# A change to a kernel

A Trainium2 kernel in Tile. Each change is traced through the code before it is run; then its result is given, and at the end why.

## The inputs

From the reference program:

~~~python
D_MODEL = 1024
BATCH = 1
SEQ = 256
DEPTH = 2
N_MIXERS = 2
POOL_WINDOWS = (2, 4, 8, 16)
N_POOL_GROUPS = len(POOL_WINDOWS)
POOL_GROUP_DIM = D_MODEL // N_POOL_GROUPS
HEAD_DIM = 64
N_HEADS = D_MODEL // HEAD_DIM
DIL_CONFIGS = ((128, 1), (512, 4), (2048, 16))
N_DIL_GROUPS = len(DIL_CONFIGS)
ATTN_WIDTH = N_HEADS * HEAD_DIM
QKV_WIDTH = N_DIL_GROUPS * 3 * ATTN_WIDTH
D_FF = 2816
MACARON_WEIGHT = 0.5
ALPHA = (2.0 * DEPTH) ** 0.25
BETA = (8.0 * DEPTH) ** -0.25
LN_EPS = 1e-5
MASK_VALUE = -1e30
kernel_name = "hybrid_pool_dilated_attn_macaron_deepnorm"
_drawn_inputs = setup_inputs
def setup_inputs(seed: int = 0) -> dict:
    key = jax.random.key(seed)
    ks = jax.random.split(key, 16)
    n_pool = (DEPTH + 1) // 2
    n_attn = DEPTH // 2
    f32 = jnp.float32
    def nrm(k, shape, scale):
        return jax.random.normal(k, shape, f32) * scale
    return {
        "x": jax.random.normal(ks[0], (BATCH, SEQ, D_MODEL), f32),
        "ffn1_w_gate": nrm(ks[1], (DEPTH, D_MODEL, D_FF), D_MODEL ** -0.5),
        "ffn1_w_up": nrm(ks[2], (DEPTH, D_MODEL, D_FF), D_MODEL ** -0.5),
        "ffn1_w_down": nrm(ks[3], (DEPTH, D_FF, D_MODEL), BETA * D_FF ** -0.5),
        "ffn2_w_gate": nrm(ks[4], (DEPTH, D_MODEL, D_FF), D_MODEL ** -0.5),
        "ffn2_w_up": nrm(ks[5], (DEPTH, D_MODEL, D_FF), D_MODEL ** -0.5),
        "ffn2_w_down": nrm(ks[6], (DEPTH, D_FF, D_MODEL), BETA * D_FF ** -0.5),
        "ln_gain": 1.0 + nrm(ks[7], (DEPTH, 3, D_MODEL), 0.02),
        "ln_bias": nrm(ks[8], (DEPTH, 3, D_MODEL), 0.02),
        "pool_w_in": nrm(ks[9], (n_pool, D_MODEL, D_MODEL), D_MODEL ** -0.5),
        "pool_w_group": nrm(ks[10], (n_pool, N_POOL_GROUPS, POOL_GROUP_DIM, POOL_GROUP_DIM),
                            POOL_GROUP_DIM ** -0.5),
        "pool_scale": 1.0 + nrm(ks[11], (n_pool, D_MODEL), 0.1),
        "pool_w_out": nrm(ks[12], (n_pool, D_MODEL, D_MODEL), BETA * D_MODEL ** -0.5),
        "attn_w_qkv": nrm(ks[13], (n_attn, D_MODEL, QKV_WIDTH), D_MODEL ** -0.5),
        "attn_w_out": nrm(ks[14], (n_attn, ATTN_WIDTH, D_MODEL), BETA * ATTN_WIDTH ** -0.5),
    }
def setup_inputs(seed=0):
    import zlib
    import numpy as np
    out = dict(_drawn_inputs(seed))
    spreads = {}
    factors = {}
    for name, (base, spread) in spreads.items():
        noise = np.random.default_rng([zlib.crc32(name.encode()), seed]).standard_normal(out[name].shape)
        drawn = base * np.exp(spread * noise) if base else spread * noise
        out[name] = jnp.asarray(drawn.astype(out[name].dtype))
    for name, factor in factors.items():
        out[name] = (out[name] * factor).astype(out[name].dtype)
    return out
~~~

## The kernel

This version passes the check below. Parts that the changes do not touch are left out, as marked.

~~~python
import math
from contextlib import ExitStack, contextmanager
import numpy as np
import concourse.bass as bass
import concourse.tile as tile
from concourse import mybir
from concourse._compat import with_exitstack
F32 = mybir.dt.float32
F32R = mybir.dt.float32r
AF = mybir.ActivationFunctionType
ALU = mybir.AluOpType
AX = mybir.AxisListType
PSUM = bass.MemoryType.PSUM
P = 128
D = 1024
S = 256
DEPTH = 2
KT = D // P
D_FF = 2816
NFF = D_FF // P
# ... lines 21 to 26 left out
LN_EPS = 1e-5
QSCALE = HEAD_DIM ** -0.5
FAR = 1e31
HALVES = (slice(0, 64), slice(64, 128))
# ... lines 31 to 55 stand in the diff
        self.kind, self.tile, self.free = kind, tile_, 0.0
# ... lines 57 to 90 stand in the diff
        j.at += 1
        self.free[engine] = start + us
        j.ready = start + us + 0.08
        if j.done:
            self.jobs.remove(j)
# ... lines 96 to 117 stand in the diff
    def _load(self, r):
        u, half = self.units[self.loads // 2], self.loads % 2
        n = u.n // 2
        start = max(r.free, self.free["sp"])
        self.nc.sync.dma_start(out=r.tile[:, :n], in_=u.src[:, half * n:(half + 1) * n])
        self.free["sp"] = start + 0.1
        self.dma = max(self.dma, start) + self.DMA_US * n / 1024
        self.landed[self.loads] = self.dma + self.LANDING_US
        self.raw_of[self.loads] = r
        r.free = None
        self.loads += 1
    def _cast(self, u, half, slot, start):
        if half == 0:
            u.slot, slot.free = slot, None
        n = u.n // 2
        raw = self.raw_of[self.casts].tile
        self.nc.scalar.copy(out=slot.tile[:, 0, half * n:(half + 1) * n], in_=raw[:, :n])
        self.free["act"] = start + self.us("act", n)
        self.cast_end[self.casts] = self.free["act"] + 0.08
        self.casts += 1
    def _sub(self, u, half, start):
        n = u.n // 2
        s = slice(half * n, (half + 1) * n)
        r = self.raw_of.pop(self.subs)
        self.nc.vector.tensor_tensor(out=u.slot.tile[:, 1, s], in0=r.tile[:, :n],
                                     in1=u.slot.tile[:, 0, s].bitcast(F32), op=ALU.subtract)
        self.free["dve"] = start + self.us("dve", n)
        r.free = u.end[half] = self.free["dve"] + 0.08
        self.subs += 1
    @staticmethod
    def us(engine, n):
        return 0.18 + n * 0.00085 if engine == "act" else 0.16 + n * 0.00104
    def act(self, n, fn):
        return ("act", self.us("act", n), fn)
# ... lines 152 to 174 stand in the diff
        return both[:, 0, :u.n], both[:, 1, :u.n]
    def release(self, u):
        u.slot.free = self.pe + self.LAG
    def product(self, us, fn):
# ... lines 179 to 184 stand in the diff
            for t in kept:
                self.until(lambda t=t: t.free is not None)
                pool.remove(t)
# ... lines 188 to 194 stand in the diff
    wpool = ctx.enter_context(tc.tile_pool(name="wpool", bufs=1))
    xpool = ctx.enter_context(tc.tile_pool(name="xpool", bufs=1))
# ... lines 197 to 203 stand in the diff
            self.tile = psum.tile([P, 512], F32, name=name)
            self.readers = []
    rings = dict(acc=[Bank(f"acc{n}") for n in range(4)], mm=[Bank(f"mm{n}") for n in range(2)],
                 tr=[Bank(f"tr{n}") for n in range(2)])
    def bank(tag):
        ring = rings[tag]
        b = ring.pop(0)
        ring.append(b)
        need(*b.readers)
        b.readers = []
        return b
# ... lines 215 to 218 left out
    def raws(pool, name, n, last=None):
        made = [Slot("raw", pool.tile([P, 1024], F32, name=f"{name}{k}")) for k in range(n)]
        for r in made:
            r.last = None if last is None else 2 * q.units.index(last) + 1
# ... lines 223 to 229 left out
    gb = lnpool.tile([P, 2, D], F32, name="gb")
    ys = [lnpool.tile([P, D], F32, name=f"y{n}") for n in range(2)]
    xs = xpool.tile([P, KT, 2 * S], F32R, name="xT")
    xh, xl = xs[:, :, :S], xs[:, :, S:]
    def split(hi, lo, src, n, scale=None):
        if scale is None:
            return [act(n, lambda: nc.scalar.copy(out=hi, in_=src)),
                    dve(n, lambda: nc.vector.tensor_tensor(out=lo, in0=src, in1=hi.bitcast(F32), op=ALU.subtract))]
# ... lines 238 to 246 stand in the diff
            nc.tensor.matmul(o, lhsT=ll, rhs=rh, start=False, stop=last)
        product(us, trace)
    def mm_wide(o, w, k, first, last):
        wh, wl = w
        def trace():
            nc.tensor.matmul(o, lhsT=wh, rhs=xs[:, k], start=first, stop=False)
            nc.tensor.matmul(o[:, S:], lhsT=wl, rhs=xh[:, k], start=False, stop=last)
# ... lines 254 to 257 left out
    def ln_params(i):
        nc.sync.dma_start(out=gb, in_=ln_p[i:i + 1].broadcast_to([P, 2, D]))
    def transpose_x(y, done, tt, b):
        ts = slice(tt * P, (tt + 1) * P)
        bs = slice(b * 4, (b + 1) * 4)
        k_ = bank("tr")
        need(done)
        tr = k_.tile.rearrange("p (k t) -> p k t", k=4)
        for k in range(4):
            c = b * 4 + k
            product(0.109, lambda: nc.tensor.transpose(tr[:, k, :], y[:, c * P:(c + 1) * P], ident))
        k_.readers.append(job(*split(xh[:, bs, ts], xl[:, bs, ts], tr, 512)))
        return k_.readers[-1]
    class LayerNorm:
        def __init__(self, y, weight, n_least):
            self.y, self.weight, self.least = y, weight, n_least
            self.stats = small.tile([P, 4, 6], F32, tag="stats", name="stats", bufs=2)
            self.pieces, self.jobs, self.at = [], [], 0
        def piece(self, b, n):
            y, weight, least, stats, a = self.y, self.weight, self.least, self.stats, b.tile[:, :n]
            s = slice(self.at, self.at + n)
            self.pieces.append(s)
            self.at = s.stop
            b.readers.append(job(dve(n, lambda: nc.vector.scalar_tensor_tensor(
                out=y[:, s], in0=y[:, s], scalar=ALPHA / weight, in1=a, op0=ALU.mult, op1=ALU.add))))
            self.jobs.append(job(*[dve(least, lambda c=c: nc.vector.bn_stats(out=stats[:, c // least, :],
                                                                              in_=y[:, c:c + least]))
                                   for c in range(s.start, s.stop, least)], after=[b.readers[-1]]))
        def end(self):
# ... lines 287 to 290 left out
            first = job(dve(50, lambda: nc.vector.bn_aggr(out=mv, in_=stats[:, :D // least])),
                        dve(1, lambda: nc.vector.tensor_scalar_add(ve, mv[:, 1:2], LN_EPS / weight ** 2)),
                        after=self.jobs)
            power = job(("pool", 0.97, lambda: nc.gpsimd.tensor_tensor(out=rstd, in0=ve, in1=neg_half, op=ALU.pow)),
                        after=[first])
            centred = []
            for s in self.pieces:
                centred.append(job(dve(s.stop - s.start + 60, lambda s=s: nc.vector.scalar_tensor_tensor(
                    out=y[:, s], in0=y[:, s], scalar=mv[:, 0:1], in1=gb[:, 0, s],
                    op0=ALU.subtract, op1=ALU.mult)), after=[first]))
            done = []
            for s in self.pieces:
                done.append(job(dve(s.stop - s.start + 60, lambda s=s: nc.vector.scalar_tensor_tensor(
                    out=y[:, s], in0=y[:, s], scalar=rstd, in1=gb[:, 1, s],
                    op0=ALU.mult, op1=ALU.add)), after=[power, *centred]))
            return done
    def finish(steps, weight, at):
        done = []
        x0 = []
        for tt in range(2):
            ln = LayerNorm(ys[tt], weight, 512)
            for n, b in enumerate(steps(tt)):
                if b is not None:
                    ln.piece(b, 512)
                if tt:
                    for half in range(2):
                        if n == at[half]:
                            x0.append(transpose_x(ys[0], done[0][half], 0, half))
            done.append(ln.end())
        return x0, [lambda b=b: transpose_x(ys[1], done[1][b], 1, b) for b in range(2)]
    def finish_last(steps, weight):
        for tt in range(2):
            ln = LayerNorm(ys[tt], weight, 512 if tt == 0 else 256)
            for b in steps(tt):
                if b is not None:
                    ln.piece(*b)
            for s, done in zip(ln.pieces, ln.end()):
                need(done)
                nc.sync.dma_start(out=out[tt * P:(tt + 1) * P, s], in_=ys[tt][:, s])
# ... lines 330 to 336 stand in the diff
        ahead = len(listed)
        listed += dn[:ahead // 2]
        for f in range(ahead, NFF):
            listed.append(gu[f])
# ... lines 341 to 343 left out
    def ffn(i, n_ln, x0, second, gu, dn, hpool):
        first, last = i == 0, i == 3
        n_major = 0 if first else N_TOKEN_MAJOR
        hT, ready = {}, {}
        n_places = N_HELD + 1
# ... lines 349 to 352 left out
        if n_major:
# ... lines 354 to 357 left out
            hmT = []
            for f in range(n_major):
                hT[f] = (hmh[:, f], hml[:, f])
            def major(tt, f):
                ts = slice(tt * P, (tt + 1) * P)
                b = bank("mm")
                ps = b.tile
# ... lines 365 to 371 stand in the diff
                    act(P, lambda: nc.scalar.activation(out=o, in_=ps[:, :P], func=AF.Silu)),
                    dve(P, lambda: nc.vector.tensor_tensor(out=o, in0=o, in1=ps[:, P:2 * P], op=ALU.mult))))
                hm_done[tt].append(b.readers[-1])
                if tt:
                    q.release(gu[f])
            def major_T(tt):
                b = bank("tr")
                tr = b.tile[:, :n_major * P]
                need(*hm_done[tt])
                for f in range(n_major):
                    fs = slice(f * P, (f + 1) * P)
                    product(0.109, lambda: nc.tensor.transpose(tr[:, fs], hm[tt][:, fs], ident))
                ts = slice(tt * P, (tt + 1) * P)
                b.readers.append(job(*split(hmh[:, :, ts], hml[:, :, ts],
                                            tr.rearrange("p (f t) -> p f t", f=n_major), n_major * P)))
                hmT.append(b.readers[-1])
            need(*x0)
# ... lines 389 to 392 left out
            need(*x1)
# ... lines 394 to 397 left out
        acc = [[bank("acc") for _ in range(2)] for _ in range(2)]
        cuts = [[512, 512], [512, 512]]
        if last:
            acc[1].append(rings["tr"][0])
            cuts[1] = [512, 256, 256]
        def down(f, tt, j):
            if j == len(acc[tt]) - 1 and tt == 1 and last and f == 0:
                need(*acc[tt][j].readers)
                acc[tt][j].readers = []
            need(ready.get(f))
            hh, hl = hT[f]
            wh, wl = q.need_unit(dn[f // 2])
# ... lines 410 to 416 stand in the diff
        done = 0
        for f in range(n_major, NFF):
            if first and f == 0:
                wh, wl = load_first()
            else:
                q.need_unit(gu[f], 1)
                wh, wl = gu[f].slot.tile[:, 0], gu[f].slot.tile[:, 1]
            whv = wh.rearrange("p (k m n) -> p k m n", k=KT, m=2)
            wlv = wl.rearrange("p (k m n) -> p k m n", k=KT, m=2)
# ... lines 426 to 432 stand in the diff
                        mm_wide(b[m].tile, (whv[:, k, m], wlv[:, k, m]), k, k == 0, k == KT - 1)
                for m in range(2):
                    b[m].readers.append(job(*join((h, up)[m], b[m].tile)))
                    jobs.append(b[m].readers[-1])
            else:
                for m in range(2):
                    b = bank("mm")
                    for k in range(KT):
                        if m == 0 and k == KT // 2:
                            q.need_unit(gu[f])
# ... lines 443 to 448 stand in the diff
                    if m == 0:
                        jobs[0] = job(act(S, lambda h=h: nc.scalar.activation(out=h, in_=h, func=AF.Silu)),
                                      after=[jobs[0]])
                q.release(gu[f])
            if first and f == 0:
                q.release(first_unit)
                jobs[0] = job(act(S, lambda h=h: nc.scalar.activation(out=h, in_=h, func=AF.Silu)), after=[jobs[0]])
            hT[f] = places[f % n_places]
            ready[f] = job(dve(S, lambda h=h: nc.vector.tensor_tensor(out=h, in0=h, in1=up, op=ALU.mult)),
                           *split(*hT[f], h, S), after=jobs)
            if f == 6:
                ln_params(n_ln)
                if first:
                    load_x()
            while n_major <= f and done < min(f, NFF - N_HELD):
                for tt in range(2):
                    for j in range(len(acc[tt])):
                        down(done, tt, j)
                done += 1
        def steps(tt):
            for j in range(len(acc[tt])):
                for f in range(NFF - N_HELD, NFF):
                    down(f, tt, j)
                    if f < NFF - 1:
                        yield None
                yield (acc[tt][j], cuts[tt][j]) if last else acc[tt][j]
        if last:
            return finish_last(steps, 0.5)
        return finish(steps, 0.5, (N_HELD, N_HELD + 1))
    def project_out(units, lhs, lhs_done, i, early, left=(), leave=None):
        ln_params(i)
        left = list(left)
        accs = [[bank("mm") for _ in range(2)], None]
        count = 0
        def one(tt, j, k):
            nonlocal count
            ts = slice(tt * P, (tt + 1) * P)
            wh, wl = q.need_unit(units[k // 2])
# ... lines 487 to 493 stand in the diff
            while left and left[0][0] <= count:
                left.pop(0)[1]()
            return accs[tt][j] if k == KT - 1 else None
        def steps(tt):
            if tt == 0:
                for k in range(early):
                    for j in range(2):
                        yield one(0, j, k)
                if left:
                    accs[1] = [bank("acc") for _ in range(2)]
                    for k in range(N_MEANWHILE):
# ... lines 505 to 515 stand in the diff
                for j in range(2):
                    for k in range(ahead if j == 0 else 0, KT):
                        yield one(1, j, k)
        return finish(steps, 1.0, AT_PROJ)
    def pool_mixer(x0, second, w, win_unit, group_unit, pp, yp):
        yT = [(yp.tile([P, S], F32R, name=f"yTh{e}"), yp.tile([P, S], F32R, name=f"yTl{e}")) for e in range(KT)]
        uh = pp.tile([P, 2, D], F32R, name="uh")
        ul = pp.tile([P, 2, D], F32R, name="ul")
        scale = pp.tile([P, KT], F32, name="scale")
        nc.sync.dma_start(out=scale, in_=pool_scale)
        u_done = {}
        need(*x0)
        x1 = []
        for tt in range(2):
# ... lines 530 to 545 stand in the diff
        m_tiles = [(pp.tile([P, 2 * S], F32R, name=f"mh{n}"), pp.tile([P, 2 * S], F32R, name=f"ml{n}"))
                   for n in range(2)]
        y_done = [None] * KT
        win = q.need_unit(win_unit)
        gw = [t.rearrange("p (g c e) -> p g c e", g=4, c=2) for t in q.need_unit(group_unit)]
        def pooled(g):
            b = bank("mm")
            for c in range(2):
                cs = slice((2 * g + c) * P, (2 * g + c + 1) * P)
# ... lines 555 to 561 stand in the diff
            return mh, ml, b.readers[-1]
        def grouped(g, m):
            b = bank("tr")
            ps = b.tile
            need(m[2])
            for e in range(2):
# ... lines 568 to 574 stand in the diff
                k = 2 * g + e
                ops.append(split(yT[k][0], yT[k][1], ps[:, e * S:(e + 1) * S], S, scale=scale[:, k:k + 1]))
            done = job(ops[0][0], ops[1][0], ops[0][1], ops[1][1])
            b.readers.append(done)
            y_done[2 * g] = y_done[2 * g + 1] = done
        before = None
        for g in range(4):
            now = pooled(g)
            if before is not None:
# ... lines 584 to 589 left out
    def attention(x0, second, v_units, qk_units, ap, op):
# ... lines 591 to 611 left out
        left = []
        step = 0
        def stepped():
            nonlocal step
            step += 1
            while left and left[0][0] <= step:
                left.pop(0)[1]()
        def values(p, tt):
            v12 = v12s[p % 2]
            ts = slice(tt * P, (tt + 1) * P)
            b = bank("mm")
            ps = b.tile
# ... lines 624 to 630 stand in the diff
            v = ap.tile([P, 2, 2, 64], F32R, tag="v0", name="v0", bufs=4)
            ops = split(v[:, :, 0, :], v[:, :, 1, :], ps[:, :P].rearrange("p (h e) -> p h e", h=2), P)
            v0s[p, tt] = v
            for c in range(2):
                for g in range(2):
                    ops.append(act(P, lambda c=c, g=g: nc.scalar.copy(
                        out=v12[HALVES[g], tt, c],
                        in_=ps[HALVES[c], P + g * P:P + (g + 1) * P].rearrange("p (h e) -> p h e", h=2))))
            b.readers.append(job(*ops))
            v_done[p, tt] = b.readers[-1]
        def scores(p, tt, qs, ks_, qk_done):
            ts = slice(tt * P, (tt + 1) * P)
            bs = [bank("acc") for _ in range(2)]
            need(*qk_done)
            sc = [b.tile for b in bs]
            sb = sc[1].rearrange("p (h g k) -> p h g k", h=2, g=2)
            k0 = ks_[0][0]
            for h in range(2):
                o = sc[0][:, h * 256:(h + 1) * 256]
                product(0.12, lambda: nc.tensor.matmul(o, lhsT=qs[0][0][:, h, ts], rhs=k0[:, h],
                                                       start=True, stop=False))
# ... lines 652 to 658 stand in the diff
                s = ap.tile([P, 384], F32, tag="s", name="s", bufs=4)
                near = small.tile([P, 1], F32, tag="nm", name="nm", bufs=8)
                nm = small.tile([P, 1], F32, tag="nm", name="nm", bufs=8)
                total = small.tile([P, 1], F32, tag="total", name="total")
# ... lines 663 to 667 left out
                def dilated(c, r, h=h, s=s, near=near, nm=nm):
                    nc.vector.tensor_tensor_reduce(
                        out=s[r, 256:].rearrange("p (g k) -> p g k", g=2),
                        in0=dist[r, tt, 256:].rearrange("p (g k) -> p g k", g=2),
                        in1=sb[r, h, :, c * 64:(c + 1) * 64],
                        scale=_alibi(2 * p + h), scalar=near[r], op0=ALU.add, op1=ALU.min, accum_out=nm[r])
                seen = job(dve(350, nearest), *[dve(220, lambda c=c, r=r, f=dilated: f(c, r))
                                                for c, r in enumerate(HALVES)])
                for b in bs:
                    b.readers.append(seen)
                soft.append((s, job(
# ... lines 679 to 681 left out
                    dve(250, lambda s=s, inv=inv: nc.vector.tensor_scalar_mul(s, s, inv)), after=[seen])))
            return soft
        def transposed(s, s_done, tt, h, ph, ph_done):
            ts = slice(tt * P, (tt + 1) * P)
            b = bank("tr")
            need(s_done)
            tr = b.tile[:, :384].rearrange("p (n q) -> p n q", n=3)
            for n in range(3):
                product(0.109, lambda: nc.tensor.transpose(tr[:, n, :], s[:, n * P:(n + 1) * P], ident))
            b.readers.append(job(*split(ph[h][0][:, :, ts], ph[h][1][:, :, ts], tr[:, 0:2, :], 256),
                                 act(P, lambda: nc.scalar.copy(out=ph[h][2][:, tt], in_=tr[:, 2, :]))))
            ph_done.append(b.readers[-1])
        def weighted(p, ph, ph_done):
# ... lines 695 to 697 left out
            b = bank("tr")
            need(v_done[p, 0], v_done[p, 1], *ph_done)
            o = b.tile.rearrange("p (h q) -> p h q", h=2)
            for h in range(2):
                def first_group(kt, part, **flags):
                    product(0.12, lambda: nc.tensor.matmul(
                        o[:, h, :], lhsT=v0[kt][:, h].rearrange("p a e -> p (a e)"),
                        rhs=ph[h][part][:, kt, :], **flags))
# ... lines 706 to 708 left out
                for tt in range(2):
                    for c, r in enumerate(HALVES):
# ... lines 711 to 720 left out
        def leave(p, qs, ks_, qk_done):
            ph = [(ap.tile([P, 2, S], F32R, tag="ph", name="ph", bufs=3),
                   ap.tile([P, 2, S], F32R, tag="pl", name="pl", bufs=3),
                   ap.tile([P, 2, P], F32, tag="p12", name="p12", bufs=3)) for _ in range(2)]
            soft, ph_done = {}, []
            def score(tt):
                soft[tt] = scores(p, tt, qs, ks_, qk_done)
            first = [lambda tt=tt: score(tt) for tt in range(2)]
            then = [lambda tt=tt, h=h: transposed(*soft[tt][h], tt, h, ph, ph_done)
                    for tt in range(2) for h in range(2)]
            begin = step + (LATER if p == 0 else 0)
            left.extend((begin + at, do) for at, do in zip(AT_LEFT, first + then + [lambda: weighted(p, ph, ph_done)]))
# ... lines 733 to 740 left out
        for p in range(N_PAIRS):
# ... lines 742 to 744 left out
            qs, ks_, qk_done = [], [], []
            for g in range(N_GROUPS):
                u = qk_units[p][g]
                wh, wl = q.need_unit(u)
                whv = wh.rearrange("p (k m n) -> p k m n", k=KT, m=2)
                wlv = wl.rearrange("p (k m n) -> p k m n", k=KT, m=2)
                ps, joined = [], []
                for m, tag in enumerate(("mm", "acc")):
# ... lines 753 to 756 left out
                    ps.append(ap.tile([P, S], F32, tag="qk", name="qk", bufs=4))
                    joined.append(job(*join(ps[m], b.tile)))
                    b.readers.append(joined[m])
                    if m == 0:
                        if g == 0:
# ... lines 762 to 765 left out
                            qk_done.append(job(
# ... lines 767 to 769 left out
                                after=[joined[0]]))
                        else:
                            qh = ap.tile([P, S], F32R, tag="qh", name="qh", bufs=2)
                            ql = ap.tile([P, S], F32R, tag="ql", name="ql", bufs=2)
                            qk_done.append(job(*split(qh, ql, ps[0], S, scale=qscale[:, p:p + 1]),
                                               after=[joined[0]]))
# ... lines 776 to 780 left out
                ops = [act(S, lambda h=h, r=r, kb=kb, k=ps[1]: nc.scalar.copy(out=kb[0][r, h, :], in_=k[r, :]))
                       for h, r in enumerate(rows)]
                ops += [dve(S, lambda h=h, r=r, kb=kb, k=ps[1], g=g: nc.vector.tensor_tensor(
                    out=kb[1][rows[1 - h] if g == 0 else r, h, :], in0=k[r, :],
                    in1=kb[0][r, h, :].bitcast(F32), op=ALU.subtract)) for h, r in enumerate(rows)]
                qk_done.append(job(*ops, after=[joined[1]]))
                qs.append((qh, ql))
                ks_.append(kb)
            leave(p, qs, ks_, qk_done)
        while len(left) > len(AT_LAST):
            left.pop(0)[1]()
        return oT, o_done, [(at, do) for at, (_, do) in zip(AT_LAST, left)]
    first_unit = Unit(ffn_gu[0, 0], 2048, ("w",))
    first_in = {}
    def load_first():
        slot = next(s for s in q.slots if s.kind == "w")
        first_unit.slot, slot.free = slot, None
        hi, lo = slot.tile[:, 0], slot.tile[:, 1]
        raw_x, raw_w = q.raws[0:2], q.raws[2:4]
        at, chunks = 0, []
        for ks in (1, 1, 2, 2, 2):
            n = ks * 256
            r = slice(at % 1024, at % 1024 + n)
            s = slice(at, at + n)
            places = raw_x[at // 1024], raw_w[at // 1024]
# ... lines 806 to 808 left out
            q.free["sp"] += 0.9
            q.dma = max(q.dma + 2 * n / 1024 * q.DMA_US, q.free["sp"])
            at += n
            chunks.append((ks, s, rx, rw, q.dma + 2.0, places if at % 1024 == 0 else ()))
        for ks, s, rx, rw, landed, places in chunks:
            k, n = s.start // 256, s.stop - s.start
            ops = split(xh[:, k:k + ks], xl[:, k:k + ks], rx.rearrange("p (k t) -> p k t", k=ks), n)
            ops += split(hi[:, s], lo[:, s], rw, n)
            j = job(ops[0], ops[2], ops[1], ops[3], ready=landed, frees=places)
            for c in range(ks):
# ... lines 819 to 821 left out
        for tt in range(2):
# ... lines 823 to 827 left out
    p_in = [Unit(pool_in[u], 2048, ("w",)) for u in range(4)]
    win_unit, group_unit = Unit(window_c, 2048, ("w", "d")), Unit(pool_group, 2048, ("w", "d"))
    p_out = [Unit(pool_out[u], 2048, ("w", "d")) for u in range(4)]
    a_v = [[Unit(attn_v[p, n], 1536, ("w",)) for n in range(2)] for p in range(N_PAIRS)]
    a_qk = [[Unit(attn_qk[p, g], 2048, ("w",)) for g in range(N_GROUPS)] for p in range(N_PAIRS)]
    a_out = [Unit(attn_out[u], 2048, ("w",)) for u in range(4)]
    q.units = gd[0][2][1:] + p_in + [win_unit, group_unit] + p_out + gd[1][2] + gd[2][2]
    for p in range(N_PAIRS):
# ... lines 836 to 841 stand in the diff
        return sctx, sctx.enter_context(tc.tile_pool(name=name, bufs=1, reuse_waits="tile", **kw))
    for r in q.raws[:4]:
        r.free = None
    dctx, dpool = scope("dpool")
# ... lines 846 to 849 left out
    x0, second = ffn(0, 0, None, None, *gd[0][:2], hpool)
    hctx.close()
    q.retire(more)
    rctx.close()
# ... lines 854 to 860 stand in the diff
    x0, second = project_out(p_out, lhs, lhs_done, 1, 6)
    yctx.close()
    hctx, hpool = scope("hpool", "right")
# ... lines 864 to 874 left out
    lhs, lhs_done, left = attention(x0, second, a_v, a_qk, ap, op)
    last = []
    def leave():
        actx.close()
        for name in ("dpool", "rawx"):
            last.append(scope(name))
        blocks(last[0][1], "d", 3)
        raws(last[1][1], "rawx", N_RAW_MORE)
    x0, second = project_out(a_out, lhs, lhs_done, 4, 7, left, leave)
    octx.close()
    hctx, hpool = scope("hpool", "right")
# ... lines 886 to 891 stand in the diff
    t = _order()
    ident = np.eye(P, dtype=np.float32)
    gap = np.abs(t[:, None] - t[None, :]).astype(np.float64)
# ... lines 895 to 899 left out
    for n in range(4):
        r, at, tt = slice(n * 64, (n + 1) * 64), HALVES[n % 2], n // 2
        dist[at, tt, :256] = near[r]
        for g, d in ((1, 4), (2, 16)):
            same = (t[r, None] - t[None, r]) % d == 0
            step = 2.0 ** (-8.0 * g / N_GROUPS)
            dist[at, tt, 192 + g * 64:256 + g * 64] = np.where(same, gap[r, r] * step, FAR)
    window = np.zeros((4, S, S), np.float32)
    for g, w in enumerate(POOL_WINDOWS):
# ... lines 909 to 913 left out
def _rows_in_pairs(w):
    lead, (k, n) = w.shape[:-2], w.shape[-2:]
    w = w.reshape(*lead, k // 256, 2, P, n)
    return np.ascontiguousarray(np.swapaxes(w, -3, -2)).reshape(*lead, k // 256, P, 2 * n)
def _layout(a):
    order = _order()
    x = np.ascontiguousarray(np.asarray(a["x"]).reshape(S, D)[order])
    gu, dn = [], []
    for i in range(DEPTH):
        for n in ("ffn1", "ffn2"):
            two = np.stack([a[f"{n}_w_gate"][i], a[f"{n}_w_up"][i]])
            two = two.reshape(2, KT, P, NFF, P).transpose(3, 2, 1, 0, 4)
            gu.append(two.reshape(NFF, P, KT * 2 * P))
            dn.append(_rows_in_pairs(a[f"{n}_w_down"][i]))
    ln = np.stack([a["ln_gain"].reshape(DEPTH * 3, D), a["ln_bias"].reshape(DEPTH * 3, D)], axis=1)
    group = a["pool_w_group"][0].reshape(4, 2, P, 256).transpose(2, 0, 1, 3).reshape(P, 2048)
    scale = a["pool_scale"][0].reshape(KT, P).T
    qkv = a["attn_w_qkv"][0].reshape(KT, P, N_GROUPS, 3, N_PAIRS, P)
    qk = qkv[:, :, :, :2].transpose(4, 2, 1, 0, 3, 5).reshape(N_PAIRS, N_GROUPS, P, KT * 2 * P)
    v = qkv[:, :, :, 2].reshape(2, 4, P, N_GROUPS, N_PAIRS, P).transpose(4, 0, 2, 1, 3, 5)
    v = v.reshape(N_PAIRS, 2, P, 4 * N_GROUPS * P)
    x_t = x.T.reshape(KT, P, S).transpose(1, 0, 2).reshape(P, KT * S)
# ... lines 936 to 938 left out
_NAMES = ["x", "x_t", "ffn_gu", "ffn_d", "ln_p", "pool_in", "pool_group", "pool_scale", "pool_out",
          "attn_qk", "attn_v", "attn_out", "ident", "dist", "qscale", "window"]
def kernel(**inputs):
    import concourse.bacc as _bacc
    from concourse.bass_utils import run_bass_kernel_spmd as _run
    nc = _bacc.Bacc("TRN2", target_bir_lowering=False, num_devices=1)
    arrays, args = {}, []
    for name, a in zip(_NAMES, _layout({k: np.asarray(v) for k, v in inputs.items()})):
# ... lines 947 to 954 stand in the diff
    return result
~~~

## The check

Each version is built for the chip and then run in the instruction-level simulator with its race detector on. The run must end, and the outputs must be finite and agree with the reference within bounds. A version can fail by a data race, a semaphore race, a deadlock, NaN or inf, wrong values, a read of memory that it has not written, or a refusal by the build. The simulator fills memory that was never written with NaN and refuses most reads of bytes that still belong to an earlier tile. Tile gives a tile its slot at its first write; tiles of one tag take their slots in the order in which the code first writes them, while other ready work may be reordered; a deadlock over slots is found when the kernel is built.

## Change 1, to the kernel above

~~~diff
--- before.py
+++ after.py
@@ -31,25 +31,40 @@
 N_TOKEN_MAJOR = 3
 N_HELD = 6
 AT_PROJ = (KT, KT + 1)
-AT_LEFT = (6, 11, 19, 22, 28, 31, 41)
+AT_LEFT = (8, 13, 20, 23, 29, 32, 42)
 LATER = 12
 N_MEANWHILE = 4
 AT_LAST = (4, 6, 10, 11, 12, 13, 15)
 N_RAW = 5
 N_RAW_MORE = 3
+N_REHEARSALS = 3
 def _alibi(h):
     return 2.0 ** (-8.0 * (h + 1) / (N_GROUPS * N_HEADS))
+class Blank:
+    def __getattr__(self, name):
+        return self
+    def __call__(self, *args, **kwargs):
+        return self
+    __getitem__ = __call__
+    def __enter__(self):
+        return self
+    def __exit__(self, *exc):
+        return False
 class Job:
-    def __init__(self, ops, ready, after, frees):
+    def __init__(self, ops, ready, after, frees, due):
         self.ops, self.at, self.ready, self.after, self.frees = ops, 0, ready, after, frees
+        self.due, self.needed = due, math.inf
     @property
     def done(self):
         return self.at == len(self.ops)
+    @property
+    def left(self):
+        return sum(us + 0.08 for _, us, _ in self.ops[self.at:])
 class Unit:
     def __init__(self, src, n, prefer):
         self.src, self.n, self.prefer = src, n, prefer
         self.slot = None
-        self.split = 0
+        self.due, self.needed = [math.inf] * 2, [math.inf] * 2
         self.end = [None, None]
 class Slot:
     def __init__(self, kind, tile_):
@@ -57,34 +72,47 @@
         self.last = None
 class Order:
     DMA_US, LANDING_US, LAG = 1.6, 2.8, 0.2
-    def __init__(self, nc):
+    def __init__(self, nc, rehearsed):
         self.nc = nc
-        self.pe = 0.0
+        self.pe = self.work = 0.0
         self.free = dict(act=0.0, dve=0.0, pool=0.0, sp=0.0)
-        self.jobs = []
+        self.jobs, self.all_jobs = [], []
+        self.job_due = rehearsed[0] if rehearsed else {}
         self.raws, self.slots = [], []
         self.units = []
         self.loads = self.casts = self.subs = 0
         self.landed, self.cast_end = {}, {}
         self.raw_of = {}
         self.dma = 0.0
+    def dues(self):
+        for j in reversed(self.all_jobs):
+            for a in j.after:
+                a.needed = min(a.needed, j.needed - sum(us + 0.08 for _, us, _ in j.ops))
+        return {n: j.needed for n, j in enumerate(self.all_jobs)}, [u.needed for u in self.units]
     def _next(self):
-        best = None
-        soon = {}
+        queues, stalled = {}, self.pe - self.work
         for j in self.jobs:
-            engine, us, fn = j.ops[j.at]
             if any(not a.done for a in j.after):
                 continue
+            engine, us, fn = j.ops[j.at]
             start = max([self.free[engine], j.ready] + [a.ready for a in j.after])
-            soon[engine] = min(soon.get(engine, 1e9), start)
-            if best is None or start < best[0]:
-                best = (start, 0, lambda j=j, start=start: self._job(j, start))
-        for start, engine, us, fn in self._weights():
-            if engine in soon and soon[engine] < start + 0.4 * us:
-                continue
-            if best is None or start < best[0]:
-                best = (start, 1, fn)
-        return best
+            queues.setdefault(engine, []).append(
+                (start, us, j.due + stalled - j.left, lambda j=j, start=start: self._job(j, start)))
+        for engine, *c in self._weights():
+            queues.setdefault(engine, []).append(tuple(c))
+        best = None
+        for c in queues.values():
+            soon = min(start for start, *_ in c)
+            first = min((o for o in c if o[0] <= soon + 0.02), key=lambda o: (o[2], o[0]))
+            end = first[0] + first[1]
+            late = [o for o in c if o[0] < end and o[2] < min(end, first[2])]
+            if late:
+                o = min(late, key=lambda o: o[2])
+                if o[0] + o[1] < first[2]:
+                    first = o
+            if best is None or first[0] < best[0]:
+                best = first
+        return best and (best[0], best[3])
     def _job(self, j, start):
         engine, us, fn = j.ops[j.at]
         fn()
@@ -96,22 +124,25 @@
             for place in j.frees:
                 place.free = j.ready
     def _weights(self):
+        stalled = self.pe - self.work
         if self.loads < 2 * len(self.units):
             raws = [r for r in self.raws if r.free is not None and (r.last is None or self.loads <= r.last)]
             if raws:
                 r = min(raws, key=lambda r: r.free)
-                yield max(r.free, self.free["sp"]), "sp", 0.1, lambda r=r: self._load(r)
+                yield "sp", max(r.free, self.free["sp"]), 0.1, 0.0, lambda r=r: self._load(r)
         if self.casts < self.loads:
             u, half = self.units[self.casts // 2], self.casts % 2
             slot = u.slot or self._slot(u)
             if slot is not None:
                 start = max(self.free["act"], self.landed[self.casts], slot.free if half == 0 else 0.0)
-                yield start, "act", self.us("act", u.n // 2), lambda u=u, half=half, slot=slot, start=start: self._cast(
+                us = self.us("act", u.n // 2)
+                yield "act", start, us, u.due[half] + stalled - us - self.us("dve", u.n // 2) - 0.2, lambda: self._cast(
                     u, half, slot, start)
         if self.subs < self.casts:
-            u, half = self.units[self.subs // 2], self.subs % 2
-            start = max(self.free["dve"], self.cast_end[self.subs])
-            yield start, "dve", self.us("dve", u.n // 2), lambda u=u, half=half, start=start: self._sub(u, half, start)
+            v, part = self.units[self.subs // 2], self.subs % 2
+            begin = max(self.free["dve"], self.cast_end[self.subs])
+            us = self.us("dve", v.n // 2)
+            yield "dve", begin, us, v.due[part] + stalled - us - 0.1, lambda: self._sub(v, part, begin)
     def _slot(self, u):
         free = [s for s in self.slots if s.free is not None and s.kind in u.prefer]
         return min(free, key=lambda s: (u.prefer.index(s.kind), s.free)) if free else None
@@ -152,23 +183,28 @@
     def dve(self, n, fn):
         return ("dve", self.us("dve", n), fn)
     def job(self, *ops, after=(), ready=None, frees=()):
-        j = Job(ops, self.pe + self.LAG if ready is None else ready, [a for a in after if a is not None], frees)
+        j = Job(ops, self.pe + self.LAG if ready is None else ready, [a for a in after if a is not None], frees,
+                self.job_due.get(len(self.all_jobs), self.work + 20))
+        self.all_jobs.append(j)
         self.jobs.append(j)
         return j
     def advance(self, to):
         while (b := self._next()) is not None and b[0] <= to:
-            b[2]()
+            b[1]()
     def until(self, done):
         while not done():
             b = self._next()
             assert b is not None, "nothing left to trace"
-            b[2]()
+            b[1]()
     def need(self, *jobs):
         for j in jobs:
             if j is not None:
+                j.needed = min(j.needed, self.work)
                 self.until(lambda: j.done)
                 self.pe = max(self.pe, j.ready)
     def need_unit(self, u, halves=2):
+        for half in range(halves):
+            u.needed[half] = min(u.needed[half], self.work)
         self.until(lambda: u.end[halves - 1] is not None)
         self.pe = max(self.pe, u.end[halves - 1])
         both = u.slot.tile
@@ -179,6 +215,7 @@
         self.advance(self.pe)
         fn()
         self.pe += us
+        self.work += us
     def retire(self, things):
         for pool in (self.raws, self.slots):
             kept = [t for t in pool if t in things]
@@ -188,7 +225,7 @@
 @with_exitstack
 def tile_trunk(ctx: ExitStack, tc: tile.TileContext, x, x_t, ffn_gu, ffn_d, ln_p, pool_in, pool_group,
                pool_scale, pool_out, attn_qk, attn_v, attn_out, ident_c, dist_c, qscale_c,
-               window_c, out):
+               window_c, out, rehearsed=None):
     nc = tc.nc
     ctx.enter_context(tc.manual_schedule())
     const = ctx.enter_context(tc.tile_pool(name="const", bufs=1))
@@ -197,7 +234,7 @@
     lnpool = ctx.enter_context(tc.tile_pool(name="lnpool", bufs=1))
     small = ctx.enter_context(tc.tile_pool(name="small", bufs=4))
     psum = ctx.enter_context(tc.tile_pool(name="psum", bufs=1, space=PSUM))
-    q = Order(nc)
+    q = Order(nc, rehearsed)
     act, dve, job, need, product = q.act, q.dve, q.job, q.need, q.product
     class Bank:
         def __init__(self, name):
@@ -238,9 +275,9 @@
         return [act(n, lambda: nc.scalar.activation(out=hi, in_=src, func=AF.Copy, scale=scale)),
                 dve(n, lambda: nc.vector.scalar_tensor_tensor(out=lo, in0=src, scalar=scale, in1=hi.bitcast(F32),
                                                               op0=ALU.mult, op1=ALU.subtract))]
-    def mm3(o, lhs, rhs, first, last):
+    def mm3(o, n, lhs, rhs, first, last):
         (lh, ll), (rh, rl) = lhs, rhs
-        us = 3 * (math.prod(o.shape[1:]) / 2400 + 0.0137)
+        us = 3 * (n / 2400 + 0.0137)
         def trace():
             nc.tensor.matmul(o, lhsT=lh, rhs=rh, start=first, stop=False)
             nc.tensor.matmul(o, lhsT=lh, rhs=rl, start=False, stop=False)
@@ -330,7 +367,7 @@
     def gu_unit(i, f):
         return Unit(ffn_gu[i, f], 2048, ("w", "d"))
     def d_unit(i, f):
-        return Unit(ffn_d[i, f], 2048, ("d",) if f > (NFF - N_HELD) // 2 - 1 else ("d", "w"))
+        return Unit(ffn_d[i, f], 2048, ("d",) if f > (NFF - N_HELD) // 2 - 1 and i < 3 else ("d", "w"))
     def ffn_units(i):
         gu, dn = [gu_unit(i, f) for f in range(NFF)], [d_unit(i, f) for f in range(NFF // 2)]
         listed = list(gu[:N_TOKEN_MAJOR + 1]) if i else list(gu[:2])
@@ -365,7 +402,7 @@
                 wh, wl = q.need_unit(gu[f])
                 for k in range(KT):
                     ks = slice(k * 256, (k + 1) * 256)
-                    mm3(ps[:, :256], (xh[:, k, ts], xl[:, k, ts]), (wh[:, ks], wl[:, ks]),
+                    mm3(ps[:, :256], 256, (xh[:, k, ts], xl[:, k, ts]), (wh[:, ks], wl[:, ks]),
                         k == 0, k == KT - 1)
                 o = hm[tt][:, f * P:(f + 1) * P]
                 b.readers.append(job(
@@ -410,7 +447,7 @@
             ts = slice(tt * P, (tt + 1) * P)
             n = cuts[tt][j]
             at = (f % 2) * D + sum(cuts[tt][:j])
-            mm3(acc[tt][j].tile[:, :n], (hh[:, ts], hl[:, ts]), (wh[:, at:at + n], wl[:, at:at + n]),
+            mm3(acc[tt][j].tile[:, :n], n, (hh[:, ts], hl[:, ts]), (wh[:, at:at + n], wl[:, at:at + n]),
                 f == 0, f == NFF - 1)
             if f % 2 and tt == 1 and j == len(acc[tt]) - 1:
                 q.release(dn[f // 2])
@@ -426,7 +463,7 @@
             h = hs[f % 2]
             jobs = []
             if first and f == 0:
-                b = [bank("mm") for _ in range(2)]
+                b = [bank("tr") for _ in range(2)]
                 for k in range(KT):
                     need(first_in[k])
                     for m in range(2):
@@ -443,6 +480,7 @@
                         mm_wide(b.tile, (whv[:, k, m], wlv[:, k, m]), k, k == 0, k == KT - 1)
                         if n_major and f == n_major and (m, k) == (1, KT // 2 - 1):
                             major_T(1)
+                            need(hmT[0])
                             ready.update({g: hmT[1] for g in range(n_major)})
                     b.readers.append(job(*join((h, up)[m], b.tile), after=[ready.get(f - 2 + m)]))
                     jobs.append(b.readers[-1])
@@ -487,7 +525,7 @@
             need(lhs_done[k])
             lh, ll = lhs[k]
             s = slice((k % 2) * D + j * 512, (k % 2) * D + (j + 1) * 512)
-            mm3(accs[tt][j].tile, (lh[:, ts], ll[:, ts]), (wh[:, s], wl[:, s]), k == 0, k == KT - 1)
+            mm3(accs[tt][j].tile, 512, (lh[:, ts], ll[:, ts]), (wh[:, s], wl[:, s]), k == 0, k == KT - 1)
             if tt == 1 and j == 1 and k % 2:
                 q.release(units[k // 2])
             count += 1
@@ -505,11 +543,11 @@
                         yield one(1, 0, k)
                     while left:
                         left.pop(0)[1]()
+                    q.until(lambda: all(j.done for j in lhs_done))
+                    leave()
                 for j in range(2):
                     for k in range(early, KT):
                         yield one(0, j, k)
-                if leave is not None:
-                    leave()
             else:
                 ahead = N_MEANWHILE if accs[1] else 0
                 accs[1] = accs[1] or [bank("acc") for _ in range(2)]
@@ -530,16 +568,18 @@
             ts = slice(tt * P, (tt + 1) * P)
             acc = [bank("acc") for _ in range(2)]
             need(*x1)
-            for k in range(KT):
+            kj = [(k, j) for k in range(KT) for j in range(2)] if tt == 0 else [
+                (k, j) for j in range(2) for k in range(KT)]
+            for k, j in kj:
                 wh, wl = q.need_unit(w[k // 2])
-                for j in range(2):
-                    s = slice((k % 2) * D + j * 512, (k % 2) * D + (j + 1) * 512)
-                    mm3(acc[j].tile, (xh[:, k, ts], xl[:, k, ts]), (wh[:, s], wl[:, s]), k == 0, k == KT - 1)
-                if tt == 0 and k in (5, 6):
+                s = slice((k % 2) * D + j * 512, (k % 2) * D + (j + 1) * 512)
+                mm3(acc[j].tile, 512, (xh[:, k, ts], xl[:, k, ts]), (wh[:, s], wl[:, s]), k == 0, k == KT - 1)
+                if tt == 0 and j == 1 and k in (5, 6):
                     x1.append(second[k - 5]())
-                if tt == 1 and k % 2:
+                if tt == 1 and j == 1 and k % 2:
                     q.release(w[k // 2])
-            for j in range(2):
+                if k < KT - 1:
+                    continue
                 s = slice(j * 512, (j + 1) * 512)
                 u_done[tt, j] = job(*split(uh[:, tt, s], ul[:, tt, s], acc[j].tile, 512))
                 acc[j].readers.append(u_done[tt, j])
@@ -555,7 +595,7 @@
                 for tt in range(2):
                     need(u_done[tt, g // 2])
                     ws = slice((4 * tt + g) * S, (4 * tt + g + 1) * S)
-                    mm3(b.tile[:, c * S:(c + 1) * S], (uh[:, tt, cs], ul[:, tt, cs]),
+                    mm3(b.tile[:, c * S:(c + 1) * S], S, (uh[:, tt, cs], ul[:, tt, cs]),
                         (win[0][:, ws], win[1][:, ws]), tt == 0, tt == 1)
             mh, ml = m_tiles[g % 2]
             b.readers.append(job(*split(mh, ml, b.tile, 512)))
@@ -568,7 +608,7 @@
                 es = slice(e * P, (e + 1) * P)
                 for c in range(2):
                     cs = slice(c * S, (c + 1) * S)
-                    mm3(ps[:, e * S:(e + 1) * S], (gw[0][:, g, c, es], gw[1][:, g, c, es]),
+                    mm3(ps[:, e * S:(e + 1) * S], S, (gw[0][:, g, c, es], gw[1][:, g, c, es]),
                         (m[0][:, cs], m[1][:, cs]), c == 0, c == 1)
             ops = []
             for e in range(2):
@@ -624,7 +664,7 @@
             for k in range(KT):
                 wh, wl = q.need_unit(v_units[p][k // 4])
                 ks = slice((k % 4) * 384, (k % 4 + 1) * 384)
-                mm3(ps[:, :384], (xh[:, k, ts], xl[:, k, ts]), (wh[:, ks], wl[:, ks]), k == 0, k == KT - 1)
+                mm3(ps[:, :384], 384, (xh[:, k, ts], xl[:, k, ts]), (wh[:, ks], wl[:, ks]), k == 0, k == KT - 1)
                 if tt == 1 and k % 4 == 3:
                     q.release(v_units[p][k // 4])
                 stepped()
@@ -652,7 +692,7 @@
                 product(0.12, lambda: nc.tensor.matmul(o, lhsT=qs[0][1][:, h, ts], rhs=k0[:, h],
                                                        start=False, stop=True))
             for g in (1, 2):
-                mm3(sb[:, :, g - 1, :], (qs[g][0][:, ts], qs[g][1][:, ts]),
+                mm3(sb[:, :, g - 1, :], 256, (qs[g][0][:, ts], qs[g][1][:, ts]),
                     tuple(t[:, :, ts] for t in ks_[g]), True, True)
             soft = []
             for h in range(2):
@@ -836,6 +876,8 @@
         q.units += a_v[p] if p > 1 else (a_v[0] + a_v[1] if p == 0 else [])
         q.units += a_qk[p]
     q.units += a_out + gd[3][2]
+    for u, due in zip(q.units, rehearsed[1] if rehearsed else ()):
+        u.due = due
     def scope(name, side=None):
         sctx = ExitStack()
         kw = dict(side=side) if side else {}
@@ -854,7 +896,7 @@
     yctx, yp = scope("yp", "right")
     pctx, pp = scope("pp")
     lhs, lhs_done = pool_mixer(x0, second, p_in, win_unit, group_unit, pp, yp)
-    need(*lhs_done)
+    q.until(lambda: all(j.done for j in lhs_done))
     pctx.close()
     rctx, rpool = scope("rawx")
     more = raws(rpool, "rawx", N_RAW_MORE, a_v[1][0])
@@ -886,6 +928,7 @@
     ffn(3, 5, x0, second, *gd[3][:2], hpool)
     for c in (hctx, last[1][0], last[0][0]):
         c.close()
+    return q.dues()
 def _order():
     return np.arange(S).reshape(16, 4, 4).transpose(2, 1, 0).reshape(-1)
 def _constants():
@@ -947,8 +990,11 @@
         arrays[f"in_{name}_dram"] = a
         args.append(nc.dram_tensor(f"in_{name}_dram", a.shape, mybir.dt.from_np(a.dtype), kind="ExternalInput").ap())
     args.append(nc.dram_tensor("out_dram", (S, D), F32, kind="ExternalOutput").ap())
+    rehearsed = None
+    for _ in range(N_REHEARSALS):
+        rehearsed = tile_trunk(Blank(), *[Blank()] * len(args), rehearsed)
     with tile.TileContext(nc) as tc:
-        tile_trunk(tc, *args)
+        tile_trunk(tc, *args, rehearsed)
     got = _run(nc, [arrays], core_ids=[0]).results[0]["out_dram"]
     result = np.empty((1, S, D), got.dtype)
     result[0, _order()] = got
~~~

### Trace

1. Hunks in order.
- `AT_LEFT` retimed; new `N_REHEARSALS`, `Blank`, `Job.due/needed/left`, `Unit.due/needed`; `Unit.split` removed.
- `Order._next` picks by deadline per engine; `_weights` yields new tuples; `job`, `need`, `need_unit` and `product` record `needed` and `work`.
- `mm3` takes `n` explicitly at every call.
- `d_unit`: for `i == 3`, late down units may also use "w" slots.
- First FFN, `f == 0`: banks "tr" instead of "mm".
- `need(hmT[0])` added after `major_T(1)`.
- `project_out`: `leave()` moved earlier, behind `q.until(all lhs_done)`.
- `pool_mixer`: loop order `kj`, splits of `uh`/`ul` moved into the loop.
- `u.due` set from rehearsal; `need(*lhs_done)` becomes `q.until`; three rehearsals run on `Blank`.

2. What is at stake. `Order` decides the trace order and which slot or raw tile a weight unit takes. No printed line increments or waits on a semaphore; Tile derives dependencies from tile accesses in traced order. A fault can therefore take the form of a reader traced before its writer, or an overwrite traced before the old reader. Among jobs, the old `_next` took the earliest start and, on a tie, the older job. The new one takes the smallest `j.due + stalled - j.left` among those within 0.02 of `soon`, and `late` can pull a later job forward. Any order between two jobs that lacks `after` or `need` is now open.

3. Weight stream. `_load` needs `r.free is not None`, set in `_sub`, and in `_job` for a job's `frees`. `_cast` needs `casts < loads`, `_sub` needs `subs < casts`, and a slot is taken only when `s.free is not None`. Counters run 0, 1, 2, … in order whatever the deadlines are. `need_unit` waits on `u.end[halves - 1]`, and subs are sequential, so half 0 precedes half 1. Do the lambdas without default arguments capture wrong values? The cast uses `u, half, slot, start`, the sub uses the new names `v, part, begin`; only `us` is rebound and no lambda reads it. Closed by the renaming.

4. Rehearsal on `Blank`. `o.shape` is no longer used in `mm3`. `qs[0][0][:, h, ts]` goes through `__getitem__`. `q.need_unit` returns a real tuple. `t in things` compares `Slot` objects. `sctx.enter_context(Blank)` finds `__enter__`/`__exit__` on the class. `tile_trunk(Blank(), *[Blank()] * len(args), rehearsed)` gives tc, 16 inputs plus `out` = 17, then `rehearsed`; the signature lists x … window_c (16) and `out`, which matches. `needed` may stay `inf`, which only sorts last. The constants at lines 21 to 26 and several helper bodies are left out.

5. `mm3` sizes: 256, `n`, 512, 512, `S`, `S`, 384, and 256 for `sb[:, :, g - 1, :]` (h=2 × k=128). They feed only `us`; the matmul operands are unchanged.

6. First FFN on "tr". `b = [tr0, tr1]`, both empty of readers at the start. `b[m].readers.append(job(*join(...)))` registers the evacuation, and the next `bank("tr")` in `transpose_x` runs `need(*b.readers)`. `start=first` clears the `has_written` bits of the whole bank on `k == 0`, as the Trainium skill page "PSUM — Partial Sum Buffer" states, and the same matmul writes all of `o`, so `o[:, S:]` accumulates inside the same group. At `f = 1`, `bank("mm")` no longer forces the `f = 0` joins. Can `f = 1` overwrite `up` early? Its join for m=1 has `after=[ready.get(f - 2 + m)]` = `ready[0]`, which follows the `f = 0` joins and the multiply. For m=0, `ready.get(-1)` is None, but it writes `hs[1]`, not `hs[0]`. At `f = 2`, m=0 waits on `ready[0]` before writing `hs[0]`; at `f = 21`, on `ready[19]` and `ready[20]`. Each reuse has its edge.

7. `places` reuse. `n_places = 7`. `ready[f]` writes `places[f % 7]`; the old content, `f - 7`, is read by `down(f - 7, ...)`. After trip `f - 1`, `done = min(f - 1, 16)`. For `f = 7`, downs 0..5 are traced, including 0. For `f = 21`, the old owner is 14 < 16, traced. The held 16..21 map to 2, 3, 4, 5, 6, 0, all distinct.

8. `hmT[0]`. `down(g, 0, j)` reads `hmh[:, g, :128]`, written by the `major_T(0)` job, while `ready[g]` names only `hmT[1]`. Under deadline order `hmT[0]` could lag; the new `need(hmT[0])` forces it before the first `down`. The call of `major_T(0)` is left out. `hm_done[tt]` covers the transposes' input.

9. LayerNorm jobs. `first` follows all stats jobs, each behind its piece; `centred` follows `first`; `done` follows `power` and all `centred`. The pieces of the next norm read `ys[tt]`: `done[1][b]` is forced by `transpose_x(ys[1], ...)` through `second`, and `done[0]` by the calls at `at`. `ln_params` overwrites `gb` at `f == 6` or at the start of `project_out`, after `need(*x1)` or the `second` calls have forced those jobs; in `pool_mixer`, `need(*x1)` runs at `tt = 1`. `stats` has `bufs=2`; `mv`, `ve`, `rstd` are defined in left-out lines.

10. `pool_mixer`. For tt=0: (0,0), (0,1), …, (7,0), (7,1). `second[0]` fires at (5,1), `second[1]` at (6,1), once each; splits are created at (7,0) and (7,1). The deferred transposes write `xh[:, bs, 128:256]`, while tt=0 reads columns 0:128. For tt=1: j=0 runs k=0..7 with no release, then j=1 releases `w[0]` at k=1 through `w[3]` at k=7, each after its last read. All four `p_in` units must sit in "w" slots together, but that held already, since tt=0 releases none. `split` binds `uh[:, tt, s]` at call time, and `pooled` does `need(u_done[tt, g // 2])`.

11. `leave()` moved. It stands under `if left:`; the pool call passes no `left` and no `leave`, the attention call passes both. `actx.close()` frees the attention tiles for `dpool`/`rawx`. Could a job still touch them afterwards? All `left` steps are popped, ending with `weighted`, which needs `v_done` and every `ph_done`; each `transposed` needs its softmax, which follows `seen`; `scores` needs `qk_done`. `q.until(all lhs_done)` then traces the output evacuations. The remaining `one(0, j, k)` reads `lhs` from `op`, closed only at `octx.close()`. The new pools carry `reuse_waits="tile"`.

12. Tagged attention tiles. `s` has 4 slots and one pair writes 2 × 2; `nm` has 8 for 8. `qh`/`ql` have `bufs=2` with two groups a pair, so pair `p`'s scores at `step + 8` and `step + 13` must be traced before pair `p + 1` writes `qh`. The shift is 2 steps; the step count per pair lies in left-out lines 733 to 756. Reordered first writes within a tag could produce a slot deadlock; the printed lines show no such cycle.

13. `d_unit` for `i == 3`, `f > 7`: `dn[8..10]` are held to the end. With "w" allowed, `dn[8]` could occupy a "w" slot while gate units remain, but each `gu[f]` accepts both kinds and is released after its trip. The slot count is left out; a starve would raise "nothing left to trace". The `until` before `pctx.close()` traces the same jobs as `need` did.

14. Weighing. Every reuse traced in steps 6 to 11 has an `after`, `need` or `until` edge, or its old reader is traced before the new writer's job is created. The residual risks are implicit job orders in attention code (wrong values or stale read) and a tag-slot deadlock, both possible only. The riskiest new access is the reuse of the attention pool's bytes after the earlier `leave()`, closed by `q.until(lambda: all(j.done for j in lhs_done))`. The forecast is a pass.

Verdict before the run: it passes the check (chance of passing: 66 in 100).

### Result

The version passed the check.

## Why change 1 passed

A near version read memory that it had not written, or went out of bounds:

~~~text
RuntimeError: Attempt to read data for sbuf tensor hml_8037 (id: 540) accessed memory that's potentially conflicting with
  - oTh5_4994 (line 630, id: 154)
~~~

From that version to this one:

~~~diff
--- before.py
+++ after.py
@@ -481,4 +481,5 @@
                         if n_major and f == n_major and (m, k) == (1, KT // 2 - 1):
                             major_T(1)
+                            need(hmT[0])
                             ready.update({g: hmT[1] for g in range(n_major)})
                     b.readers.append(job(*join((h, up)[m], b.tile), after=[ready.get(f - 2 + m)]))
~~~

The change replaces earliest-start tracing in `Order._next` with tracing by deadline, so two jobs on one engine keep an order only through `after`, `need` or `until`. The rule comes from the code: a job's instructions are traced only when `_job` calls `fn()`, and Tile orders accesses by what was traced earlier.

The exposed place is `major_T`. Each call splits one token half into `hmh[:, :, ts]` and `hml[:, :, ts]`. Yet `ready.update({g: hmT[1] for g in range(n_major)})` makes `down` wait only for the second job. `down(f, 0, j)` reads `hl[:, ts]`, columns 0 to 127, which `hmT[0]` writes.

In the old scheduler `hmT[0]` was created earlier, had an earlier `ready`, and went first on both engines. Under deadlines `hmT[1]` is needed at the first `down`, while no printed line needs `hmT[0]` until its "tr" bank is taken again, so its subtraction can lag.

The near version shows this. A read of `hml_8037` met bytes still belonging to `oTh5_4994`, a tile whose name is that of attention's output `oT` (its `tile()` line is left out); the only FFN after attention is the last one, so the read is there. The only printed reader of `hml` is the `lhsT=ll` matmul of `mm3` in `down`; the message does not name the instruction. `need(hmT[0])` traces both writes before that read. The chip case is not run.

The trace in hindsight. Step 8 decided it: `down` reads the half written by the `major_T(0)` job while `ready[g]` names only `hmT[1]`, and `need(hmT[0])` closes the gap. It named `hmh`; the message names `hml`, the second write of the same job. One slip is found: step 12 leaves out `LATER`, so for pair 0 the scores come at `step + 20` and `step + 25`, not at `step + 8` and `step + 13`. Steps 4, 9, 11, 12 and 13 rested partly on left-out lines: helper bodies, `mv`/`rstd`, the body of `weighted`, the step count per pair and the slot count. The pass settles those doubts for this build in the simulator: no tag deadlock, no starved weight slot, no stale `qh`. Step 14 ranked the earlier `leave()` as the riskiest access; the near run points to `hml`.

To carry over. When a change alters how a trace-time scheduler orders pending jobs, check each tile that several jobs fill. The reader must wait, by `need`, `after` or `until`, on every one of those writers whose bytes it reads, not only on the last one created.
